# A change to a kernel

A Trainium2 kernel in raw Bass. Each change is traced through the code before it is run; then its result is given, and at the end why.

## The inputs

From the reference program:

~~~python
D_MODEL = 1024
BATCH = 1
SEQ = 1024
DEPTH = 1
DEC_BATCH = 1
DEC_SEQ = 512
PAST_LEN = 128
D_MIX = D_MODEL
HEAD_DIM = 64
CONV_W = 3 * D_MIX // 8
FOURIER_W = D_MIX // 4
SGU_W = D_MIX - CONV_W - FOURIER_W
CONV_HEADS = CONV_W // HEAD_DIM
FOURIER_GROUPS = FOURIER_W // HEAD_DIM
SGU_HEADS = SGU_W // HEAD_DIM
CONV_K = 3
CHUNK = 128
IN_W = 3 * CONV_W + FOURIER_W + 2 * SGU_W
SPLITS = (CONV_W, 2 * CONV_W, 3 * CONV_W, 3 * CONV_W + FOURIER_W, 3 * CONV_W + FOURIER_W + SGU_W)
N_EXPERTS = 16
CAPACITY_FACTOR = 2
D_EXPERT = D_MODEL
N_MOD = 6
EPS = 1e-6
kernel_name = 'hybrid_parallel_conv_fourier_sgu_ec_moe_encoder'
_drawn_inputs = setup_inputs
def setup_inputs(seed: int = 0) -> dict:
    key = jax.random.key(seed)
    ks = jax.random.split(key, 24)
    nrm = jax.random.normal
    f32 = jnp.float32
    return {
        'x_prompt': nrm(ks[0], (BATCH, SEQ, D_MODEL), f32),
        'x_sample': nrm(ks[1], (DEC_BATCH, DEC_SEQ, D_MODEL), f32),
        'c_prompt': nrm(ks[2], (BATCH, D_MODEL), f32),
        'c_sample': nrm(ks[3], (DEC_BATCH, D_MODEL), f32),
        'w_ada': nrm(ks[4], (DEPTH, D_MODEL, N_MOD * D_MODEL), f32) * (0.5 * D_MODEL ** -0.5),
        'b_ada': nrm(ks[5], (DEPTH, N_MOD * D_MODEL), f32) * 0.02,
        'g_mix': 1.0 + 0.02 * nrm(ks[6], (DEPTH, D_MODEL), f32),
        'w_in': nrm(ks[7], (DEPTH, D_MODEL, IN_W), f32) * D_MODEL ** -0.5,
        'conv_w': nrm(ks[8], (DEPTH, CONV_K, CONV_W), f32) * CONV_K ** -0.5,
        'g_sgu': 1.0 + 0.02 * nrm(ks[9], (DEPTH, SGU_W), f32),
        'w_spatial': nrm(ks[10], (DEPTH, SGU_HEADS, CHUNK, CHUNK), f32) * CHUNK ** -0.5,
        'b_spatial': 1.0 + 0.02 * nrm(ks[11], (DEPTH, SGU_HEADS, CHUNK), f32),
        'g_grp': 1.0 + 0.02 * nrm(ks[12], (DEPTH, D_MIX), f32),
        'w_out': nrm(ks[13], (DEPTH, D_MIX, D_MODEL), f32) * D_MIX ** -0.5,
        'g_ffn': 1.0 + 0.02 * nrm(ks[14], (DEPTH, D_MODEL), f32),
        'w_router': nrm(ks[15], (DEPTH, D_MODEL, N_EXPERTS), f32) * D_MODEL ** -0.5,
        'w_gate': nrm(ks[16], (DEPTH, N_EXPERTS, D_MODEL, D_EXPERT), f32) * D_MODEL ** -0.5,
        'w_up': nrm(ks[17], (DEPTH, N_EXPERTS, D_MODEL, D_EXPERT), f32) * D_MODEL ** -0.5,
        'w_down': nrm(ks[18], (DEPTH, N_EXPERTS, D_EXPERT, D_MODEL), f32) * D_EXPERT ** -0.5,
        'g_final': 1.0 + 0.02 * nrm(ks[19], (D_MODEL,), f32),
    }
def setup_inputs(seed=0):
    import zlib
    import numpy as np
    out = dict(_drawn_inputs(seed))
    spreads = {}
    factors = {'g_mix': 5.952,
     'g_sgu': 8.0,
     'b_spatial': 8.0,
     'g_grp': 8.0,
     'g_ffn': 8.0,
     'g_final': 2.829}
    for name, (base, spread) in spreads.items():
        noise = np.random.default_rng([zlib.crc32(name.encode()), seed]).standard_normal(out[name].shape)
        drawn = base * np.exp(spread * noise) if base else spread * noise
        out[name] = __import__('jax').numpy.asarray(drawn.astype(out[name].dtype))
    for name, factor in factors.items():
        out[name] = (out[name] * factor).astype(out[name].dtype)
    return out
~~~

## The kernel

This version passes the check below. Parts that the changes do not touch are left out, as marked.

~~~python
import numpy as np
import concourse.bass as bass
from concourse import mybir
P = 128
D = 1024
KB = D // P
W = (1024, 512)
BASE = (0, W[0])
TOK = sum(W)
NT = TOK // P
GT = 4
GW = GT * P
NG = tuple(w // GW for w in W)
TL = tuple(w // P for w in W)
T0 = (0, TL[0])
# ... lines 16 to 18 left out
COL = {"zb": 0, "zc": CONV_W, "za": 2 * CONV_W, "zf": 3 * CONV_W, "zu": 3 * CONV_W + FOUR_W,
       "zv": 3 * CONV_W + FOUR_W + SGU_W}
EPS = 1e-6
NE = 16
# ... lines 23 to 27 left out
RS, SR = 3, 4
# ... lines 29 to 35 left out
F32, F32R, U32 = mybir.dt.float32, mybir.dt.float32r, mybir.dt.uint32
ACT = mybir.ActivationFunctionType
# ... lines 38 to 54 stand in the diff
    out, blocks, ada = [], 0, 0
    for name in order:
        step = (name[:-1], int(name[-1]))
        out.append(step)
        if step[0] in COL:
            blocks += 1
# ... lines 61 to 65 left out
def weight_stream():
    out = []
    for s in range(2):
        for kind, i in z_steps(s):
            if kind == "ada":
                out.append(("ada", i))
            elif kind in COL:
                out.append(("wi", s, kind, i))
# ... lines 74 to 81 stand in the diff
def bank_events():
    events = []
# ... lines 84 to 87 left out
    def job(*key):
        opened(*key)
        filled(*key)
# ... lines 91 to 94 left out
        for half in range(2):
# ... lines 96 to 102 left out
    for kind, i in FIRST:
# ... lines 104 to 106 left out
    for kind, i in FIRST:
# ... lines 108 to 111 left out
    for kind, i in FIRST:
        filled(kind, 0, i, 0)
    x_blocks(0, 1, 6, 8)
    for kind, i in FIRST:
        filled(kind, 0, i, 1)
    for s in range(2):
        for n, (kind, i) in enumerate(z_steps(s)):
# ... lines 119 to 141 left out
            for what, t in ROUTER.get(n, ()) if s else ():
# ... lines 143 to 146 left out
                if what == "logits":
                    job("lg", 0, t)
            if s and n == AFF_STEP:
                for g in range(NG[0]):
                    job("aff", 0, g)
        for name in ("even", "odd"):
            for fb in range(2):
# ... lines 154 to 160 stand in the diff
            if t >= 3:
                job("lt", s, t - 3)
            if s and t == IDX_TILE:
                job("idx", 0)
            for k in NORMS:
                for h in range(2):
# ... lines 167 to 172 stand in the diff
                job("lg", s, t - 2)
        if s == 0:
# ... lines 175 to 191 left out
def drainer_of(key):
# ... lines 193 to 195 left out
    if name == "ssq":
        return "dve_sums"
    if name in ("hT", "h2T"):
        return "act" if key[3] % 2 == 0 else "dve"
    if name == "ab":
# ... lines 201 to 207 stand in the diff
    home, before, user, now_open, left = {}, {}, {}, set(), {b: -1 for b in range(8)}
    last_ada = max(n for n, (what, key) in enumerate(events) if key in ADA_HALF)
    for n, (what, key) in enumerate(events):
# ... lines 211 to 238 left out
def encoder_kernel(nc, a, y_p, y_s):
    K = 1024
# ... lines 241 to 243 left out
    def pair(name, offsets, shape, dt=F32):
        return [at(f"{name}{s}", offsets[s] * K, shape(W[s]), dt) for s in range(2)]
# ... lines 246 to 253 left out
    wo = at("wo", 96 * K, [KB, 2, D], F32R)
    xg = pair("xg", (128, 0), lambda w: [w // GW, GT, D])
# ... lines 256 to 264 stand in the diff
    ada_w = at("ada_w", 0, [2, 2, GT, D])
    v = pair("v", (156, 162), lambda w: [w // P, SGU_W])
    AB = pair("AB", (168, 168), lambda w: [w // (2 * P), 2, 2, 2, P])
    SQ = [pair(f"SQ{k}_", o, lambda w: [w]) for k, o in enumerate(((164, 166), (176, 172), (156, 162)))]
    sqt = [pair(f"sqt{k}_", o, lambda w: [w]) for k, o in enumerate(((160, 164), (180, 174), (160, 164)))]
# ... lines 270 to 273 left out
    shf_b = at("shf_b", 168 * K, [D])
    gsf_b = at("gsf_b", 172 * K, [D])
# ... lines 276 to 278 left out
    x2 = at("x2", 72 * K, [2, D])
    h2 = at("h2", 80 * K, [GT, D])
# ... lines 281 to 307 left out
    def small(name, shape, dt=F32):
        t = at(name, top[0], shape, dt)
        n = 4
        for x in shape:
            n *= x
        top[0] += (n + 31) // 32 * 32
        return t
# ... lines 315 to 320 stand in the diff
    gsm = small("gsm", [2, 2, 2, 2])
    ssx = small("ssx", [NT])
    rsx = small("rsx", [NT])
    ssv = small("ssv", [NT])
    rsy = small("rsy", [NT, 3])
    ss2 = small("ss2", [NT])
    rs2 = small("rs2", [NT])
# ... lines 328 to 335 left out
    rowg = small("rowg", [2, NE], U32)
    halfrow = small("halfrow", [1])
# ... lines 338 to 340 left out
    icur = small("icur", [2], U32)
# ... lines 342 to 351 left out
    def sems(*names):
        return [sem(n) for n in names]
# ... lines 354 to 357 left out
    home, before = bank_plan(events)
# ... lines 359 to 367 left out
    def wait_filled(eng, *key):
        eng.wait_ge(bank_filled, index[key] + 1)
    def wait_drained(eng, *key):
        eng.wait_ge(drained[drainer[key]], nth[key])
    def bank(*key):
        return ps[:, home[key], :]
# ... lines 374 to 409 left out
    rows_in, small_in, wsp_in, bsp_in = sems("rows_in", "small_in", "wsp_in", "bsp_in")
    brow_in, brow_zero = sems("brow_in", "brow_zero")
    ada_in = [sem(f"ada_in{i}") for i in range(2 * KB)]
    x_in = [sem(f"x_in{i}") for i in range(3)]
    gtm_in, ffn_in, gtf_in = sems("gtm_in", "ffn_in", "gtf_in")
# ... lines 415 to 418 left out
    gfin_in, fin_in, fin_out = sem("gfin_in"), [sem(f"fin_in{i}") for i in range(NT)], sem("fin_out")
    xe_in, scattered = sems("xe_in", "scattered")
    sp_tick, pool_tick = sems("sp_tick", "pool_tick")
    dve_step, act_step = sems("dve_step", "act_step")
# ... lines 423 to 432 stand in the diff
    t_filled, t_hi, t_lo = sems("t_filled", "t_hi", "t_lo")
    gu_filled, lo_copied, gu_summed = sems("gu_filled", "lo_copied", "gu_summed")
    silu_done, hid_done, hid_hi, hid_lo = sems("silu_done", "hid_done", "hid_hi", "hid_lo")
    d_used, ysl_copied, ye_sum, ye_ready, ye_free = sems("d_used", "ysl_copied", "ye_sum", "ye_ready", "ye_free")
    gate_cur, idx_cur = sems("gate_cur", "idx_cur")
    ssf_ready, var_f, std_f, rsf_ready, fin_ready = sems("ssf_ready", "var_f", "std_f", "rsf_ready", "fin_ready")
    accg_in, rows_sum, ssr_ready, var_r, std_r, rows_ready, rows_out, root_set = sems(
        "accg_in", "rows_sum", "ssr_ready", "var_r", "std_r", "rows_ready", "rows_out", "root_set")
    x_of = (a["x_prompt"][0], a["x_sample"][0])
    seq_of = [0] * TL[0] + [1] * TL[1]
    def x_rows(tt):
        s = seq_of[tt]
        return x_of[s][P * (tt - T0[s]):P * (tt - T0[s] + 1), :]
# ... lines 446 to 461 left out
    with nc.Block() as block:
        @block.sync
        def _(sp):
# ... lines 465 to 470 left out
            def load_stream(n):
# ... lines 472 to 489 left out
                elif c[0] == "wi":
                    col = COL[c[2]] + P * c[3]
# ... lines 492 to 520 left out
            for s in range(2):
# ... lines 522 to 530 left out
                wait_filled(sp, "ssq", s, 1)
                sp.dma_start(gsf_b[:, :], mod_d[s:s + 1, 4 * D:5 * D].to_broadcast([P, D])).then_inc(ffn_in, 16)
# ... lines 533 to 542 left out
                for t in range(TL[s]):
                    tt = T0[s] + t
                    if s == 0 and t == GT:
# ... lines 546 to 552 stand in the diff
                    sp.dma_start(acc_d[P * tt:P * (tt + 1), :], x2[:, tt % 2, :]).then_inc(x2_out[tt % 2], 16)
                    sp.dma_start(h2_d[P * tt:P * (tt + 1), :], h2[:, tt % GT, :]).then_inc(h2_out[tt % GT], 16)
# ... lines 555 to 577 left out
            for tt in range(NT):
                sp.wait_ge(fin_ready, tt + 1)
                sp.dma_start(out_rows(tt), fin[tt][:, :]).then_inc(fin_out, 16)
            sp.wait_ge(fin_out, 16 * NT)
            sp.wait_ge(rows_out, 32)
# ... lines 583 to 588 stand in the diff
            pool.wait_ge(brow_zero, 2)
            for s in range(2):
# ... lines 591 to 606 left out
            def gather(e, copies):
                pool.tensor_copy(icur[:, :], rowg[:, :, bass.ds(e, 1)].rearrange("p a b -> p (a b)")
                                 ).then_inc(idx_cur, 1)
                pool.wait_ge(idx_cur, copies)
                pool.sem_inc(pool_tick, 1)
                pool.indirect_dma_start(xe[:, 0, :], None, h2_d, bass.IndirectOffsetOnAxis(ap=icur[:, 0:1], axis=0)
                                        ).then_inc(xe_in, 16)
                pool.indirect_dma_start(xe[:, 1, 0:D // 2], None, h2_half,
                                        bass.IndirectOffsetOnAxis(ap=icur[:, 1:2], axis=0)).then_inc(xe_in, 16)
            def scatter(e, copies):
                pool.tensor_copy(iscat[:, :], rowid[:, :, bass.ds(e, 1)].rearrange("p a b -> p (a b)")
                                 ).then_inc(idx_cur, 1)
                pool.wait_ge(idx_cur, copies)
                pool.wait_ge(ye_ready, e * 3 + 3)
                pool.sem_inc(pool_tick, 1)
                pool.indirect_dma_start(acc_d, bass.IndirectOffsetOnAxis(ap=iscat[:, 0:1], axis=0), ye[:, 0, :],
                                        None, compute_op=ALU.add).then_inc(scattered, 16)
                pool.indirect_dma_start(acc_d, bass.IndirectOffsetOnAxis(ap=iscat[0:CAP_S, 1:2], axis=0),
                                        ye[0:CAP_S, 1, :], None, compute_op=ALU.add).then_inc(scattered, 16)
                pool.wait_ge(scattered, e * 32 + 32)
                pool.nop().then_inc(ye_free, 1)
            pool.wait_ge(routed, 3)
            wait_filled(pool, "out", 1, TL[1] - 1, 1, 1)
            for i in range(GT):
                pool.wait_ge(h2_out[i], 16 * TL[0] // GT)
            pool.tensor_copy(icur[:, 0:1], rowg[:, 0, 0:1]).then_inc(idx_cur, 1)
# ... lines 633 to 640 stand in the diff
                pool.wait_ge(h2_out[i], 16 * NT // GT)
            pool.nop().then_inc(ye_free, 1)
# ... lines 643 to 648 stand in the diff
                scatter(e, e * 2 + 4)
            pool.tensor_copy(iscat[:, :], rowid[:, :, NE - 1:NE].rearrange("p a b -> p (a b)")).then_inc(idx_cur, 1)
            pool.wait_ge(gu_filled, NE * FB)
            pool.wait_ge(idx_cur, NE * 2 + 1)
            pool.indirect_dma_start(accg[:, 0, :], None, acc_d, bass.IndirectOffsetOnAxis(ap=iscat[:, 0:1], axis=0)
                                    ).then_inc(accg_in, 16)
            pool.indirect_dma_start(accg[0:CAP_S, 1, :], None, acc_d,
                                    bass.IndirectOffsetOnAxis(ap=iscat[0:CAP_S, 1:2], axis=0)).then_inc(accg_in, 16)
            pool.wait_ge(fin_out, 16 * NT)
# ... lines 658 to 664 left out
        def _(act):
            n_step, n_split = [0], [0]
            def step(ins):
                ins.then_inc(act_step, 1)
                n_step[0] += 1
            def after_step():
                act.wait_ge(act_step, n_step[0])
            def drain(ins, *key):
                assert drainer[key] == "act"
                ins.then_inc(drained["act"], 1)
            def split_hi(c):
                n = raw_n[c]
# ... lines 677 to 682 stand in the diff
                        wait_filled(act, "ssq", 0, 2)
                else:
# ... lines 685 to 687 left out
                act.activation(dst, wraw[:, n % RS, :], ACT.Copy).then_inc(ws_hi, 1)
# ... lines 689 to 715 left out
            def hT_drains(s, g, pairs):
                act.wait_ge(gsm_ready, 2 if pairs.stop <= 2 else 4)
                cols = slice(GW * g, GW * (g + 1))
                for i in pairs:
# ... lines 720 to 724 left out
                    step(act.activation(tmp, bank("hT", s, g, 2 * i), ACT.Identity, bias=shift_of(s, 2 * i),
                                        scale=scale_of(s, 2 * i)))
# ... lines 727 to 738 left out
            def squares(s, k, blocks):
                for b in blocks:
                    n = b - BLOCKS[k][0]
                    if n or k == 0:
                        act.wait_ge(sq_added, 5 * s + {(2, 1): 0, (2, 2): 1, (0, 0): 2, (0, 1): 2, (0, 2): 3, (1, 1): 4}[k, n])
                    act.activation((sqt if n else SQ)[k][s][:, :], Y[s][:, b, :], ACT.Square).then_inc(sq_done, 1)
# ... lines 745 to 748 left out
            def mixers(s):
# ... lines 750 to 753 left out
                for g in range(NG[s]):
                    cols = slice(GW * g, GW * (g + 1))
                    for kind, i in FIRST:
                        wait_filled(act, kind, s, i, g)
                        drain(act.activation(zfT[s][:, i, cols], bank(kind, s, i, g), ACT.Copy), kind, s, i, g)
                for n, (kind, i) in enumerate(z_steps(s)):
                    if kind in COL:
                        split_ahead(("wi", s, kind, i))
                    if (kind, i) == ("zc", 0):
                        act.wait_ge(var_v, s + 1)
                        r = ssv[:, T0[s]:T0[s] + TL[s]]
                        act.activation(r, r, ACT.Sqrt).then_inc(std_v, 1)
# ... lines 766 to 768 left out
                    for g in range(NG[s]):
                        cols = slice(GW * g, GW * (g + 1))
# ... lines 771 to 778 stand in the diff
                                act.wait_ge(x2_out[0], 16 * TL[0] // 2)
                                act.wait_ge(x2_out[1], 16 * TL[0] // 2)
                            drain(act.activation(Y[s][:, 5 + i, cols], bank("zu", s, i, g), ACT.Gelu_apprx_tanh),
                                  "zu", s, i, g)
                        if kind == "zv":
                            m = NG[s] * i + g
                            wait_filled(act, "zv", s, i, g)
                            if m >= 2:
# ... lines 787 to 792 stand in the diff
                        for c in range(TL[s] // 2):
                            wait_filled(act, "ab", s, c, 0)
                            drain(act.activation(AB[s][:, c, 1, :, :, :].rearrange("p a b c -> p (a b c)"),
                                                 bank("ab", s, c, 0), ACT.Copy), "ab", s, c, 0)
                    if (kind, i) == ("zb", 0):
                        wait_drained(act, "sv", s, 2, NG[s] - 1)
                        squares(s, 2, BLOCKS[2])
                    if (kind, i) == ("za", 1):
                        wait_drained(act, "zb", s, 0, NG[s] - 1)
# ... lines 802 to 804 left out
                    if (kind, i) == ("za", 2):
                        wait_drained(act, "zb", s, 1, NG[s] - 1)
# ... lines 807 to 809 left out
            def y_split_hi(s, blocks):
                for b in blocks:
                    act.activation(Yhl[s][:, :, b, 0, :], Y[s][:, b, :].rearrange("p (g n) -> p g n", n=GW), ACT.Copy,
                                   scale=VT[:, V_GGRP + b:V_GGRP + b + 1]).then_inc(y_hi, 1)
            def mixers_end(s):
                half = W[s] // 2
                def w_out_hi(n):
                    if s == 0:
                        split_next(n)
# ... lines 819 to 825 stand in the diff
                    for i in range(2):
                        act.wait_ge(mod_out[i], 32 * N_ADA // 2)
                for fb in range(2):
                    wait_filled(act, "even", s, fb)
                    drain(act.activation(Y[s][:, 3 + fb, half:2 * half].rearrange("p (k q) -> p q k", q=2),
                                         bank("even", s, fb)[:, 0:half].rearrange("p (q k) -> p q k", q=2), ACT.Copy),
                          "even", s, fb)
                w_out_hi(3)
                for fb in range(2):
# ... lines 835 to 842 stand in the diff
                wait_h2t_free(act, s, t)
                drain(act.activation(h2T[:, 0:GT, :].rearrange("p b n -> p (b n)"), bank("h2T", s, t, 0), ACT.Copy),
                      "h2T", s, t, 0)
            def lg_drain(s, t):
                wait_filled(act, "lg", s, t)
# ... lines 848 to 853 stand in the diff
                        h2T_drain(s, t - 2)
                    for h in range(2):
                        wait_filled(act, "out", s, t, NORMS[0], h)
# ... lines 857 to 861 left out
                        drain(act.activation(x2[:, tt % 2, GW * h:GW * (h + 1)], bank("out", s, t, NORMS[0], h), ACT.Copy,
                                             scale=rsy[:, tt, NORMS[0]:NORMS[0] + 1]), "out", s, t, NORMS[0], h)
# ... lines 864 to 872 left out
                    act.wait_ge(x2_ready, tt + 1)
                    if t >= GT:
# ... lines 875 to 882 stand in the diff
                        split_next(2)
                if s:
# ... lines 885 to 977 left out
        def _(pe):
# ... lines 979 to 1047 left out
            def w_in_block(s, kind, i):
# ... lines 1049 to 1051 left out
                for k in range(KB):
                    cols = slice(P * k, P * (k + 1))
# ... lines 1054 to 1103 left out
            def square_sums(s, k):
                pe.wait_ge(sq_added, 5 * s + {2: 2, 0: 4, 1: 5}[k])
                pe.wait_ge(ones_set, 1)
                out = open_bank("ssq", s, k)
                for t in range(TL[s]):
                    ins = pe.matmul(out[:, t:t + 1], SQ[k][s][:, P * t:P * (t + 1)], ones[:, :], start=True, stop=True)
                fill(ins, "ssq", s, k)
# ... lines 1111 to 1142 left out
            def w_out_tile(s, t):
                tile = slice(P * (t % GT), P * (t % GT + 1))
                for k in NORMS:
                    blocks = BLOCKS[k]
                    out = [open_bank("out", s, t, k, h) for h in range(2)]
                    if t == 0:
                        pe.wait_ge(y_lo, KB * s + (6, 8, 3)[k])
                        if s == 0:
                            pe.wait_ge(ws_lo, max(split_n["wo", b] for b in blocks) + 1)
                    for b in blocks:
                        for y, w in ((0, 0), (0, 1), (1, 0)):
                            for h in range(2):
                                last = b == blocks[-1] and y == 1
                                ins = mm(out[h], Yhl[s][:, t // GT, b, y, tile], wo[:, b, w, GW * h:GW * (h + 1)],
# ... lines 1157 to 1165 stand in the diff
                        tr = pe.transpose(out[:, P * b:P * (b + 1)], h2[:, t % GT, col:col + P], ident[:, :])
                    fill(tr, "h2T", s, t, half)
            def router_logits(s, t):
                out = open_bank("lg", s, t)
# ... lines 1170 to 1176 left out
            def router_tokens(s, t):
                out = open_bank("lt", s, t)
                wait_drained(pe, "lg", s, t)
# ... lines 1180 to 1222 left out
            z_first(0, 1, 2)
            z_first(0, 1, 3)
# ... lines 1225 to 1231 stand in the diff
                    if t >= 3:
                        router_tokens(s, t - 3)
                    if s and t == IDX_TILE:
# ... lines 1235 to 1255 left out
            def tokens(e):
                pe.wait_ge(xe_in, e * 32 + 32)
                for k in range(4):
                    for i in range(2):
                        cols = slice(P * (k + 4 * i), P * (k + 4 * i + 1))
# ... lines 1261 to 1320 left out
        def _(dve):
            n_step, n_split = [0], [0]
            def step(ins):
                ins.then_inc(dve_step, 1)
                n_step[0] += 1
            def after_step():
                dve.wait_ge(dve_step, n_step[0])
            def drain(ins, *key):
                ins.then_inc(drained[drainer[key]], 1)
# ... lines 1330 to 1344 left out
            for j in (2, 3):
                after_step()
                ins = dve.tensor_tensor(sel[:, :], sel[:, :], ident[:, 32 * j:32 * j + NE], ALU.add)
# ... lines 1348 to 1350 left out
            def ada_drain(n):
                cols = stage_r[:, n % 2, :]
# ... lines 1353 to 1356 left out
            def x_norm(s, g):
# ... lines 1358 to 1364 left out
                for t in range(GT):
                    x = xg[s][:, g, t, :]
                    dve.tensor_scalar(x, x, rsx[:, tt + t:tt + t + 1], None, ALU.mult).then_inc(xn_ready, 1)
            def hT_drains(s, g, pairs):
                cols = slice(GW * g, GW * (g + 1))
                for i in pairs:
# ... lines 1371 to 1373 left out
                    dve.tensor_scalar(tmp, bank("hT", s, g, b), scale_of(s, b), shift_of(s, b),
                                      ALU.mult, ALU.add).then_inc(ht_mod, 1)
                    wait_drained(dve, "hT", s, g, b - 1)
                    dve.tensor_tensor(hT[s][:, 1, b - 1, cols], ht_a[s][n % 2][:, :],
                                      hT[s][:, 0, b - 1, cols].bitcast(F32), ALU.subtract).then_inc(hT_lo, 1)
                    dve.wait_ge(hT_hi, n + 1)
                    drain(dve.tensor_tensor(hT[s][:, 1, b, cols], tmp, hT[s][:, 0, b, cols].bitcast(F32),
# ... lines 1381 to 1392 stand in the diff
                for t in range(TL[s]):
                    if t:
                        after_step()
                    step(dve.tensor_tensor_reduce(vjunk[s][:, :], v[s][:, t, :], v[s][:, t, :], 1.0, 0.0, ALU.mult,
                                                  ALU.add, r[:, t:t + 1]))
                after_step()
# ... lines 1399 to 1407 stand in the diff
                for t in range(TL[s]):
                    dve.tensor_scalar(v[s][:, t, :], v[s][:, t, :], r[:, t:t + 1], None, ALU.mult).then_inc(v_ready, 1)
            def ab_drains(s):
                for c in range(TL[s] // 2):
                    both = [AB[s][:, c, q, :, :, :].rearrange("p a b c -> p (a b c)") for q in range(2)]
                    wait_filled(dve, "ab", s, c, 1)
                    wait_drained(dve, "ab", s, c, 0)
                    step(dve.tensor_tensor(both[0], both[1], bank("ab", s, c, 1), ALU.add))
                    after_step()
                    drain(dve.tensor_tensor(both[1], both[1], bank("ab", s, c, 1), ALU.subtract), "ab", s, c, 1)
            def add_square(s, n):
                k, need = ((2, 2), (2, 3), (0, 5), (0, 6), (1, 8))[n]
                dve.wait_ge(sq_done, KB * s + need)
                if n:
                    dve.wait_ge(sq_added, 5 * s + n)
                dve.tensor_tensor(SQ[k][s][:, :], SQ[k][s][:, :], sqt[k][s][:, :], ALU.add).then_inc(sq_added, 1)
# ... lines 1424 to 1426 left out
                drain(dve.tensor_scalar(rsy[:, tiles, k], bank("ssq", s, k)[:, 0:TL[s]],
                                        1.0 / (CONV_W, FOUR_W, SGU_W)[k], EPS, ALU.mult, ALU.add), "ssq", s, k)
# ... lines 1429 to 1434 left out
            def mixers(s, between):
# ... lines 1436 to 1439 left out
                for n, (kind, i) in enumerate(z_steps(s)):
# ... lines 1441 to 1448 left out
                    if (kind, i) == ("zc", 2):
                        rs_inverse(s, 2)
                    for g in range(NG[s]):
                        cols = slice(GW * g, GW * (g + 1))
# ... lines 1453 to 1469 stand in the diff
                                dve.wait_ge(h2_out[j], 16 * TL[0] // GT)
                        v_sums(s)
                    if kind == "za":
                        wait_drained(dve, "za", s, i, NG[s] - 1)
# ... lines 1474 to 1484 left out
            def gating(s):
                dve.wait_ge(bsp_in, 16 * N_SGU)
                for i in range(3):
                    for g in range(NG[s]):
                        cols = slice(GW * g, GW * (g + 1))
# ... lines 1490 to 1498 left out
                        wait_drained(dve, "zu", s, i, g)
                        drain(dve.tensor_tensor(Y[s][:, 5 + i, cols], Y[s][:, 5 + i, cols], svt[:, :], ALU.mult),
                              "sv", s, i, g)
            n_y = [0]
            def y_split_lo(s, blocks):
                for b in blocks:
                    n_y[0] += 1
                    dve.wait_ge(y_hi, n_y[0])
                    dve.scalar_tensor_tensor(out=Yhl[s][:, :, b, 1, :],
                                             in0=Y[s][:, b, :].rearrange("p (g n) -> p g n", n=GW),
                                             scalar=VT[:, V_GGRP + b:V_GGRP + b + 1],
                                             in1=Yhl[s][:, :, b, 0, :].bitcast(F32), op0=ALU.mult, op1=ALU.subtract
                                             ).then_inc(y_lo, 1)
            def mixers_end(s):
                half = W[s] // 2
                def w_out_lo(n):
# ... lines 1515 to 1526 stand in the diff
                    o = bank("odd", s, fb)[:, 0:half].rearrange("p (q k) -> p q k", q=2)
                    e = Y[s][:, 3 + fb, half:2 * half].rearrange("p (k q) -> p q k", q=2)
# ... lines 1529 to 1538 stand in the diff
                wait_h2t_free(dve, s, t)
                drain(dve.tensor_copy(h2T[:, GT:KB, :].rearrange("p b n -> p (b n)"), bank("h2T", s, t, 1)),
                      "h2T", s, t, 1)
            def lt_drain(s, t):
                wait_filled(dve, "lt", s, t)
                drain(dve.tensor_copy(L[s][:, t, :], bank("lt", s, t)[:, 0:NE]), "lt", s, t)
            def residual(s):
                dve.wait_ge(gtm_in, 16 * (s + 1))
                for t in range(TL[s]):
# ... lines 1548 to 1554 left out
                    for k, before in zip(NORMS[1:], NORMS):
# ... lines 1556 to 1558 left out
                        for h in range(2):
# ... lines 1560 to 1562 left out
                            drain(dve.scalar_tensor_tensor(out=o, in0=bank("out", s, t, k, h),
# ... lines 1564 to 1568 left out
                    wait_drained(dve, "out", s, t, NORMS[2], 1)
# ... lines 1570 to 1572 left out
                    after_step()
                    dve.tensor_tensor(o, o, xr[:, tt % 2, :], ALU.add).then_inc(x2_ready, 1)
                    if t == 0:
                        dve.wait_ge(ffn_in, 48 * (s + 1))
# ... lines 1577 to 1596 stand in the diff
                        split_next(2)
                if s:
# ... lines 1599 to 1638 left out
            def topk_end(s):
                cap = CAPS[s]
                first, second = slice(0, NE), slice(HALF_AT, HALF_AT + NE)
                v0, i0, other, where = vals[first, 0:cap], idxf[first, 0:cap], merge_v[first, 0:cap], merge_i[first, 0:cap]
                after_step()
                step(dve.tensor_copy(other, vals[second, 0:cap][:, ::-1]))
                step(dve.tensor_scalar(where, idxu[second, 0:cap][:, ::-1], float(W[s] // 2), None, ALU.add))
                step(dve.tensor_copy(i0, idxu[first, 0:cap]))
                after_step()
                step(dve.tensor_tensor(merge_m[first, 0:cap], v0, other, ALU.is_ge))
                step(dve.tensor_tensor(i0, i0, where, ALU.subtract))
                after_step()
                step(dve.tensor_tensor(v0, v0, other, ALU.max))
                step(dve.tensor_tensor(i0, i0, merge_m[first, 0:cap], ALU.mult))
                after_step()
                ins = dve.tensor_tensor(i0, i0, where, ALU.add)
                if s:
                    step(ins)
                    after_step()
                    ins = dve.tensor_copy(idxf[0:NE, CAP_S:2 * CAP_S], idxf[0:NE, 0:CAP_S])
# ... lines 1659 to 1671 stand in the diff
                if s:
                    dve.tensor_scalar(rowg[:, 1, :], bank("idx", 1)[:, NE:2 * NE], 2.0, halfrow[:, 0:1], ALU.mult, ALU.add
                                      ).then_inc(routed, 1)
                else:
                    dve.tensor_copy(rowg[:, 0, :], bank("idx", 0)[:, NE:2 * NE]).then_inc(routed, 1)
                if s:
                    dve.tensor_copy(rowy[0:cap, :], bank("idx", 1)[0:cap, 2 * NE - 1:2 * NE]).then_inc(routed, 1)
                dve.wait_ge(routed, 7 if s else 3)
                drain(dve.memset(tick[:, 0:1], 0.0), "idx", s)
                wait_drained(dve, "idx", s)
            def mod_drain(half):
                dve.wait_ge(brow_in, 16 * 6)
                wait_filled(dve, "adam", half)
                drain(dve.tensor_tensor(stage_m[:, half, :], ada_bank("adam", half), brow_m[:, half, :], ALU.add),
# ... lines 1686 to 1753 left out
            def outputs(e):
# ... lines 1755 to 1759 left out
                for n in range(2):
                    cols = slice(GW * n, GW * (n + 1))
# ... lines 1762 to 1809 left out
            def last_outputs():
# ... lines 1811 to 1820 left out
                for n in range(2):
                    cols = slice(GW * n, GW * (n + 1))
# ... lines 1823 to 1863 left out
~~~

## The check

Each version is built for the chip and then run in the instruction-level simulator with its race detector on. The run must end, and the outputs must be finite and agree with the reference within bounds. A version can fail by a data race, a semaphore race, a deadlock, NaN or inf, wrong values, a read of memory that it has not written, or a refusal by the build. The simulator fills memory that was never written with NaN and refuses most reads of bytes that still belong to an earlier tile. The race detector takes semaphore waits and drains, with what follows from them, as order. Queue order serves between TensorE's matmuls and transposes, except in the row-tile case below; on another engine it does not order a compute instruction's write after an earlier compute instruction's read, whatever the distance. It also counts as data races, when nothing orders them, two engines on one PSUM bank and 32-partition quadrant, reads included; two matmuls from different row tiles of one tiling mode into one bank and quadrant; and two Pool instructions in which different Q7 cores both read or both write the same 16 partitions, the cores being counted from each operand's start partition. A wait on an engine's compute instruction covers its earlier compute instructions. Most reads of SBUF or PSUM bytes last written under another tensor's name are refused, padding included.

## Change 1, to the kernel above

~~~diff
--- before.py
+++ after.py
@@ -38,17 +38,17 @@
 ALU = mybir.AluOpType
 AX = mybir.AxisListType
 V_C, V_GMIX, V_GGRP, V_CONV, V_GSGU, V_N = 0, 16, 24, 32, 41, 44
-IDX_TILE = 1
+IDX_TILE = 2
 HALF_AT = 32
 NORMS = (2, 0, 1)
 BLOCKS = (range(0, 3), range(3, 5), range(5, 8))
 SPLIT_ORDER = [b for k in NORMS for b in BLOCKS[k]]
-ROUTER = {2: (("tokens", 5), ("blocks", 6)), 3: (("logits", 6),), 4: (("tokens", 6), ("blocks", 7)), 6: (("logits", 7),),
-          8: (("tokens", 7),)}
-SOFTMAX_STEP, AFF_STEP = 8, 10
-ROUNDS = {11: 2, 12: 2, 14: 1, 15: 2, 16: 2, 17: 1, 19: 2, 20: 2, 21: 1, 22: 1}
+ROUTER = {2: (("tokens", 5), ("blocks", 6)), 3: (("logits", 6),), 4: (("tokens", 6), ("blocks", 7)), 5: (("logits", 7),),
+          6: (("tokens", 7),)}
+SOFTMAX_STEP, AFF_STEP = 6, 8
+ROUNDS = {9: 1, 10: 2, 11: 2, 12: 2, 14: 2, 15: 2, 16: 2, 17: 1, 19: 1, 20: 1}
 FIRST = (("zf", 0), ("zf", 1))
-WO_AHEAD = {("zb", 1): 6, ("zc", 2): 7}
+WO_AHEAD = {("zb", 0): 5, ("zb", 1): 6, ("zc", 2): 7}
 def z_steps(s):
     order = ["zf0", "zf1", "zv0", "ab0", "zv1", "vt0", "zv2", "vt1", "zu0", "vt2", "zu1", "zu2", "zc0", "sv0", "za0", "zb0",
              "zc1", "za1", "ssq2", "zb1", "zc2", "za2", "zb2"]
@@ -74,8 +74,8 @@
                 if s == 0 and (kind, i) in WO_AHEAD:
                     out.append(("wo", WO_AHEAD[kind, i]))
         if s == 0:
-            out += [("dft", 0, 0), ("dft", 0, 1), ("wo", 5), ("dft", 0, 2), ("dft", 0, 3)]
-            out += [("wo", b) for b in (0, 1, 2, 3, 4)]
+            out += [("dft", 0, 0), ("dft", 0, 1), ("dft", 0, 2), ("wo", 0), ("dft", 0, 3)]
+            out += [("wo", b) for b in (1, 2, 3, 4)]
         else:
             out += [("dft", 1, m) for m in range(TL[1] // 2)]
     return out
@@ -154,7 +154,6 @@
                 opened(name, s, fb)
             for fb in range(2):
                 filled(name, s, fb)
-        job("ssq", s, 0)
         for t in range(TL[s]):
             if t >= 2:
                 router_blocks(s, t - 2)
@@ -167,6 +166,8 @@
                     opened("out", s, t, k, h)
                 for h in range(2):
                     filled("out", s, t, k, h)
+                if t == 0 and k == NORMS[0]:
+                    job("ssq", s, 0)
             if t == 0:
                 job("ssq", s, 1)
             if t >= 2:
@@ -201,7 +202,7 @@
         return "dve" if key[3] else "act"
     if name == "out":
         return "act" if key[3] == NORMS[0] else "dve"
-    return "act" if name in ("zc", "zf", "zu", "zv", "lg", "even") else "dve"
+    return "act" if name in ("zc", "zf", "zu", "zv", "vt", "lg", "even") else "dve"
 ADA_HALF = {("adam", 0): 0, ("mod", 0): 1, ("adam", 1): 0, ("mod", 1): 1, ("ada", 0): 0, ("ada", 1): 1, ("ada", 2): 0,
             ("ada", 3): 1}
 def bank_plan(events):
@@ -256,9 +257,8 @@
     ht_a = [[at(f"ht_a{s}{n}", o * K, [GW]) for n, o in enumerate(offs)] for s, offs in enumerate(((160, 162), (176, 178)))]
     ht_d = [[at(f"ht_d{s}{n}", o * K, [GW]) for n, o in enumerate(offs)] for s, offs in enumerate(((164, 166), (196, 162)))]
     xjunk = pair("xjunk", (168, 16), lambda w: [D])
-    zc_sb = pair("zc_sb", (128, 88), lambda w: [w])
-    a_pad = pair("a_pad", (132, 90), lambda w: [w + 2])
-    cv = pair("cv", (137, 93), lambda w: [w])
+    zca = pair("zca", (128, 88), lambda w: [w])
+    cv = pair("cv", (132, 90), lambda w: [w])
     zfT = pair("zfT", (142, 80), lambda w: [2, w])
     vF = pair("vF", (150, 84), lambda w: [2, GW])
     vjunk = pair("vjunk", (132, 90), lambda w: [SGU_W])
@@ -315,6 +315,7 @@
     silw = small("silw", [KB, 32])
     ident = small("ident_sb", [P])
     ones = small("ones", [1])
+    eps = small("eps", [1])
     VT = small("VT", [V_N])
     silc = small("silc", [16])
     modT = small("modT", [2, 2, 4, 2])
@@ -423,10 +424,10 @@
     ones_set, silw_zero, silc_ready, silw_ready = sems("ones_set", "silw_zero", "silc_ready", "silw_ready")
     ssx_ready, var_x, std_x, xn_ready = sems("ssx_ready", "var_x", "std_x", "xn_ready")
     gsm_ready, ht_mod, hT_hi, hT_lo = sems("gsm_ready", "ht_mod", "hT_hi", "hT_lo")
-    var_v, std_v, v_ready, pads_set = sems("var_v", "std_v", "v_ready", "pads_set")
+    var_v, std_v, v_ready, conv_done = sems("var_v", "std_v", "v_ready", "conv_done")
     y_hi, y_lo, sq_done, sq_added, std_y, rsy_ready = sems("y_hi", "y_lo", "sq_done", "sq_added", "std_y", "rsy_ready")
-    gsf_ready, x2_ready, ss2_ready, var_2, std_2, h2_ready = sems(
-        "gsf_ready", "x2_ready", "ss2_ready", "var_2", "std_2", "h2_ready")
+    gsf_ready, x2_ready, ss2_ready, std_2, h2_ready, h2_first = sems(
+        "gsf_ready", "x2_ready", "ss2_ready", "std_2", "h2_ready", "h2_first")
     sel_ready, wrt_in, exp_in, exp_out, aff_ready, topk_ready, routed = sems(
         "sel_ready", "wrt_in", "exp_in", "exp_out", "aff_ready", "topk_ready", "routed")
     w_hi, w_split = sems("w_hi", "w_split")
@@ -546,7 +547,7 @@
                         wait_filled(sp, "out", 0, GT - 1, 1, 1)
                         load_x(1, 0)
                     if s == 0 and t == TL[0] - 1:
-                        for n in range(2):
+                        for n in range(RS):
                             load_stream(n_next[0])
                             n_next[0] += 1
                     sp.wait_ge(h2_ready, tt + 1)
@@ -583,6 +584,7 @@
         @block.gpsimd
         def _(pool):
             pool.memset(ones[:, :], 1.0).then_inc(ones_set, 1)
+            pool.memset(eps[:, :], EPS).then_inc(ones_set, 1)
             pool.memset(silw[:, :, :], 0.0).then_inc(silw_zero, 1)
             pool.memset(brow_m[:, :, :], 0.0).then_inc(brow_zero, 1)
             pool.memset(brow_r[:, :, :], 0.0).then_inc(brow_zero, 1)
@@ -633,8 +635,6 @@
             pool.wait_ge(idx_cur, 1)
             pool.indirect_dma_start(xe[:, 0, :], None, h2_d[0:W[0], :],
                                     bass.IndirectOffsetOnAxis(ap=icur[:, 0:1], axis=0)).then_inc(xe_in, 16)
-            pool.wait_ge(routed, 7)
-            pool.tensor_copy(icur[:, 1:2], rowg[:, 1, 0:1]).then_inc(idx_cur, 1)
             for i in range(2):
                 pool.wait_ge(x2_out[i], 16 * NT // 2)
             for i in range(GT):
@@ -643,6 +643,7 @@
             pool.wait_ge(idx_cur, 2)
             pool.indirect_dma_start(xe[:, 1, 0:D // 2], None, h2_half,
                                     bass.IndirectOffsetOnAxis(ap=icur[:, 1:2], axis=0)).then_inc(xe_in, 16)
+            pool.wait_ge(routed, 7)
             with pool.Fori(0, NE - 1) as e:
                 pool.wait_ge(t_filled, e * 4 + 4)
                 gather(e + 1, e * 2 + 3)
@@ -677,6 +678,8 @@
                 act.wait_ge(ws_in[n % RS], 16 * (n // RS + 1))
                 if c[0] == "wo":
                     dst = wo[:, c[1], 0, :]
+                    if c[1] == 5:
+                        wait_filled(act, "ab", 0, TL[0] // 2 - 1, 1)
                     if c[1] == 6:
                         wait_filled(act, "vt", 0, 2, NG[0] - 1)
                     if c[1] == 7:
@@ -771,8 +774,8 @@
                         if kind == "zc":
                             wait_filled(act, "zc", s, i, g)
                             if i:
-                                wait_drained(act, "za", s, i - 1, g)
-                            drain(act.activation(zc_sb[s][:, cols], bank("zc", s, i, g), ACT.Copy), "zc", s, i, g)
+                                act.wait_ge(conv_done, 3 * s + i)
+                            drain(act.activation(zca[s][:, cols], bank("zc", s, i, g), ACT.Copy), "zc", s, i, g)
                         if kind == "zu":
                             wait_filled(act, "zu", s, i, g)
                             if s and not i and not g:
@@ -787,6 +790,13 @@
                                 wait_filled(act, "vt", s, (m - 2) // NG[s], (m - 2) % NG[s])
                             drain(act.activation(vF[s][:, m % 2, :], bank("zv", s, i, g), ACT.Gelu_apprx_tanh),
                                   "zv", s, i, g)
+                        if kind == "vt":
+                            wait_filled(act, "vt", s, i, g)
+                            if s and not i:
+                                act.wait_ge(h2_ready, T0[1])
+                            drain(act.activation(v[s][:, GT * g:GT * (g + 1), P * i:P * (i + 1)],
+                                                 bank("vt", s, i, g).rearrange("p (a n) -> p a n", a=GT), ACT.Copy),
+                                  "vt", s, i, g)
                     if kind == "ab":
                         if s:
                             act.wait_ge(h2_ready, T0[1])
@@ -819,7 +829,6 @@
                 wait_filled(act, "zb", s, 2, NG[s] - 1)
                 y_split_hi(s, range(5, KB))
                 wait_drained(act, "zb", s, 2, NG[s] - 1)
-                w_out_hi(1)
                 y_split_hi(s, range(3))
                 squares(s, 0, (2,))
                 if s == 0:
@@ -835,8 +844,8 @@
                     wait_drained(act, "odd", s, fb)
                     y_split_hi(s, [3 + fb])
                 w_out_hi(2)
+                squares(s, 1, BLOCKS[1])
                 rs_root(s, 0)
-                squares(s, 1, BLOCKS[1])
                 act.wait_ge(rsy_ready, 3 * s + 1)
             def h2T_drain(s, t):
                 wait_filled(act, "h2T", s, t, 0)
@@ -848,6 +857,7 @@
                 wait_lgt_free(act, s, t)
                 drain(act.activation(lgT[:, :], bank("lg", s, t)[:, 0:P], ACT.Copy), "lg", s, t)
             def residual(s):
+                act.wait_ge(ones_set, 2)
                 for t in range(TL[s]):
                     tt = T0[s] + t
                     if t >= 2:
@@ -875,8 +885,9 @@
                         act.wait_ge(h2_out[tt % GT], 16 * (tt // GT))
                     act.activation(h2[:, tt % GT, :], x2[:, tt % 2, :], ACT.Square, accum_out=ss2[:, tt:tt + 1]
                                    ).then_inc(ss2_ready, 1)
-                    act.wait_ge(var_2, tt + 1)
-                    act.activation(rs2[:, tt:tt + 1], rs2[:, tt:tt + 1], ACT.Sqrt).then_inc(std_2, 1)
+                    act.wait_ge(ss2_ready, tt + 1)
+                    act.activation(rs2[:, tt:tt + 1], ss2[:, tt:tt + 1], ACT.Sqrt, bias=eps[:, :], scale=1.0 / D
+                                   ).then_inc(std_2, 1)
                     if s == 0 and t == GT + 1:
                         x_stats(1, 0)
                     if s == 0 and t == GT + 2:
@@ -1157,9 +1168,14 @@
                                          b == blocks[0] and y == w == 0, last)
                                 if last:
                                     fill(ins, "out", s, t, k, h)
+                    if t == 0 and k == NORMS[0]:
+                        square_sums(s, 0)
             def router_blocks(s, t):
-                pe.wait_ge(h2_ready, T0[s] + t + 1)
                 for half in range(2):
+                    if T0[s] + t == NT - 1 and half == 0:
+                        pe.wait_ge(h2_first, 1)
+                    else:
+                        pe.wait_ge(h2_ready, T0[s] + t + 1)
                     out = open_bank("h2T", s, t, half)
                     for b in range(GT):
                         col = P * (GT * half + b)
@@ -1225,7 +1241,6 @@
             for s in range(2):
                 mixers(s)
                 sequence_dft(s)
-                square_sums(s, 0)
                 for t in range(TL[s]):
                     if t >= 2:
                         router_blocks(s, t - 2)
@@ -1381,12 +1396,15 @@
                                             ALU.subtract), "hT", s, g, b)
             def convolution(s, i):
                 w = [VT[:, V_CONV + 3 * k + i:V_CONV + 3 * k + i + 1] for k in range(3)]
-                step(dve.tensor_scalar(cv[s][:, :], a_pad[s][:, 1:1 + W[s]], w[1], None, ALU.mult))
-                for k in (0, 2):
-                    after_step()
-                    step(dve.scalar_tensor_tensor(out=cv[s][:, :], in0=a_pad[s][:, k:k + W[s]], scalar=w[k],
-                                                  in1=cv[s][:, :], op0=ALU.mult, op1=ALU.add))
+                w_, a_, out = W[s], zca[s], cv[s]
+                step(dve.tensor_scalar(out[:, :], a_[:, :], w[1], None, ALU.mult))
                 after_step()
+                step(dve.scalar_tensor_tensor(out=out[:, 1:w_], in0=a_[:, 0:w_ - 1], scalar=w[0], in1=out[:, 1:w_],
+                                              op0=ALU.mult, op1=ALU.add))
+                after_step()
+                dve.scalar_tensor_tensor(out=out[:, 0:w_ - 1], in0=a_[:, 1:w_], scalar=w[2], in1=out[:, 0:w_ - 1],
+                                         op0=ALU.mult, op1=ALU.add).then_inc(conv_done, 1)
+                dve.wait_ge(conv_done, 3 * s + i + 1)
             def v_sums(s):
                 r = ssv[:, T0[s]:T0[s] + TL[s]]
                 wait_drained(dve, "vt", s, 2, NG[s] - 1)
@@ -1399,9 +1417,6 @@
                 dve.tensor_scalar(r, r, 1.0 / SGU_W, EPS, ALU.mult, ALU.add).then_inc(var_v, 1)
             def v_norm(s):
                 r = ssv[:, T0[s]:T0[s] + TL[s]]
-                for n, col in enumerate((0, W[s] + 1)):
-                    dve.memset(a_pad[s][:, col:col + 1], 0.0).then_inc(pads_set, 1)
-                dve.wait_ge(pads_set, 2 * (s + 1))
                 dve.wait_ge(std_v, s + 1)
                 step(dve.reciprocal(r, r))
                 after_step()
@@ -1453,17 +1468,12 @@
                         if kind == "za":
                             wait_filled(dve, "za", s, i, g)
                             wait_drained(dve, "zc", s, i, g)
-                            drain(dve.tensor_tensor(a_pad[s][:, 1 + GW * g:1 + GW * (g + 1)], bank("za", s, i, g),
-                                                    zc_sb[s][:, cols], ALU.mult), "za", s, i, g)
+                            drain(dve.tensor_tensor(zca[s][:, cols], bank("za", s, i, g), zca[s][:, cols], ALU.mult),
+                                  "za", s, i, g)
                         if kind == "zb":
                             wait_filled(dve, "zb", s, i, g)
                             drain(dve.tensor_tensor(Y[s][:, i, cols], bank("zb", s, i, g), cv[s][:, cols], ALU.mult),
                                   "zb", s, i, g)
-                        if kind == "vt":
-                            wait_filled(dve, "vt", s, i, g)
-                            drain(dve.tensor_copy(v[s][:, GT * g:GT * (g + 1), P * i:P * (i + 1)],
-                                                  bank("vt", s, i, g).rearrange("p (a n) -> p a n", a=GT)),
-                                  "vt", s, i, g)
                     if (kind, i) == ("vt", 2):
                         if s:
                             for j in range(2, GT):
@@ -1515,12 +1525,9 @@
                     if s == 0:
                         split_next(n)
                 y_split_lo(s, range(5, KB))
-                w_out_lo(1)
                 y_split_lo(s, range(3))
                 add_square(s, 3)
-                if s:
-                    topk_end(0)
-                w_out_lo(3)
+                w_out_lo(2)
                 for fb in range(2):
                     wait_filled(dve, "odd", s, fb)
                     wait_drained(dve, "even", s, fb)
@@ -1529,10 +1536,11 @@
                     step(dve.tensor_tensor(Y[s][:, 3 + fb, 0:half].rearrange("p (k q) -> p q k", q=2), o, e, ALU.add))
                     after_step()
                     drain(dve.tensor_tensor(e, e, o, ALU.subtract), "odd", s, fb)
+                w_out_lo(1)
                 y_split_lo(s, (3, 4))
                 w_out_lo(2)
+                add_square(s, 4)
                 rs_var(s, 0)
-                add_square(s, 4)
                 rs_inverse(s, 0)
             def h2T_drain(s, t):
                 wait_filled(dve, "h2T", s, t, 1)
@@ -1577,20 +1585,23 @@
                         dve.scalar_tensor_tensor(out=gsf_b[:, :], in0=gsf_b[:, :], scalar=1.0, in1=gffn_b[:, :],
                                                  op0=ALU.add, op1=ALU.mult).then_inc(gsf_ready, 1)
                         dve.wait_ge(gsf_ready, s + 1)
+                    if s and t == 0:
+                        topk_end(0)
                     if s and t == TL[1] - 1:
                         h2T_drain(1, t - 1)
                         lt_drain(1, t - 2)
                     r = rs2[:, tt:tt + 1]
-                    dve.wait_ge(ss2_ready, tt + 1)
-                    dve.tensor_scalar(r, ss2[:, tt:tt + 1], 1.0 / D, EPS, ALU.mult, ALU.add).then_inc(var_2, 1)
                     dve.wait_ge(std_2, tt + 1)
                     step(dve.reciprocal(r, r))
                     after_step()
-                    hh = h2[:, tt % GT, :]
-                    step(dve.scalar_tensor_tensor(out=hh, in0=x2[:, tt % 2, :], scalar=r, in1=gsf_b[:, :],
-                                                  op0=ALU.mult, op1=ALU.mult))
-                    after_step()
-                    dve.tensor_tensor(hh, hh, shf_b[:, :], ALU.add).then_inc(h2_ready, 1)
+                    parts = 2 if tt == NT - 1 else 1
+                    for n in range(parts):
+                        cols = slice(D // parts * n, D // parts * (n + 1))
+                        hh = h2[:, tt % GT, cols]
+                        step(dve.scalar_tensor_tensor(out=hh, in0=x2[:, tt % 2, cols], scalar=r, in1=gsf_b[:, cols],
+                                                      op0=ALU.mult, op1=ALU.mult))
+                        after_step()
+                        dve.tensor_tensor(hh, hh, shf_b[:, cols], ALU.add).then_inc(h2_first if n + 1 < parts else h2_ready, 1)
                     if s == 0 and t == GT + 1:
                         x_norm(1, 0)
                     if s == 0 and t == GT + 2:
@@ -1659,13 +1670,16 @@
                 ins.then_inc(topk_ready, 1)
             def chosen(s):
                 cap = CAPS[s]
-                wait_filled(dve, "idx", s)
                 if s:
                     step(dve.memset(halfrow[0:CAP_S, :], float(2 * BASE[s])))
                     step(dve.memset(halfrow[CAP_S:P, :], float(2 * BASE[s] + 1)))
                     step(dve.memset(gates[cap:P, s, :], 0.0))
                     step(dve.memset(rowid[cap:P, s, :], 0))
                     after_step()
+                wait_filled(dve, "idx", s)
+                if s:
+                    dve.tensor_scalar(icur[:, 1:2], bank("idx", 1)[:, NE:NE + 1], 2.0, halfrow[:, 0:1], ALU.mult, ALU.add
+                                      ).then_inc(idx_cur, 1)
                 dve.tensor_copy(gates[0:cap, s, :], bank("idx", s)[0:cap, 0:NE]).then_inc(routed, 1)
                 dve.tensor_scalar(rowid[0:cap, s, :], bank("idx", s)[0:cap, NE:2 * NE], float(BASE[s]), None, ALU.add
                                   ).then_inc(routed, 1)
~~~

### Trace

1. The hunks, in order.
 - Constants: IDX_TILE 1→2, new `ROUTER`, `SOFTMAX_STEP`, `AFF_STEP`, `ROUNDS`, and wo 5 moved ahead to ("zb",0).
 - Stream: wo 5 leaves the tail, and wo 0 goes before dft 3.
 - Events: `ssq s 0` comes after the first out group.
 - Drainer: vt moves to ACT.
 - Buffers: `zca` replaces `zc_sb`/`a_pad`, cv moves to 132K/90K, `eps` is new.
 - Semaphores: `conv_done`, `h2_first` in; `pads_set`, `var_2` out.
 - SP: RS loads instead of 2.
 - Pool: eps memset; the icur column 1 copy is gone and `routed` 7 is waited later.
 - ACT: guard for wo 5, zc wait, vt drain, split counts, squares before root, Sqrt with eps.
 - PE: `square_sums(s, 0)` moved, `h2_first` wait.
 - DVE: convolution, pads, za in place, vt drain gone, split counts, topk_end(0) later, last h2 tile in two parts, `chosen` writes icur column 1 and increments `idx_cur`.

2. ROUNDS. Old sum 2+2+1+2+2+1+2+2+1+1 = 16. New sum 1+2+2+2+2+2+2+1+1+1 = 16. The count is kept. Logits 7 at step 5 follow blocks 7 at step 4, and tokens 7 come at 6, the softmax step, as tokens 7 and softmax shared step 8 before. The first rounds at 9 follow aff at 8. Buffers of the rounds are in left-out lines.

3. Stream and split counts. The tail of s=0 holds wo 0..4: five raw blocks. ACT does `w_out_hi(3)` and `w_out_hi(2)`: 5. DVE does 2+1+2 = 5. The split order near the end is wo7, za2, zb2, wo0, wo1, wo2, wo3, wo4. With RS = 3, wo0 takes dft 0's slot, wo1 dft 2's, wo2 wo0's, wo3 dft 3's and wo4 wo1's, so wo2 in hi(3) needs wo0's lo, done in `w_out_lo(2)` before the odd drains; wo3 needs the odd fill; wo4 needs wo1's lo, in the same call as wo0's. No cycle.

4. wo 5 occupies 96K + 5·8K = 136K..144K. Old cv at 137K would collide; new cv is 132K..136K. zfT[0] starts at 142K and is read for ab. The guard `wait_filled(act, "ab", 0, TL[0] // 2 - 1, 1)` is the last ab chunk, 3. The DVE lo half follows the ACT hi. wo 4 at 128K..136K covers zca and cv, but it is split after `wait_drained(act, "odd", s, fb)`, which DVE reaches after all zb drains. Closed.

5. Convolution. zca[0] is 128K..132K and cv[0] 132K..136K; for s=1, 88K..90K and 90K..92K. The taps: out[1:w] takes a[0:w-1] with w[0], out[0:w-1] takes a[1:w] with w[2]. The zero pads are thereby reproduced, and out[0] and out[w-1] come from the first operation. Every later write of cv waits on the earlier one by after_step. ACT refills zca for i=1 after `conv_done` 3s+1, which the last DVE reader of zca increments. For i=2 it is 3s+2. For s=1, i=0, zca[1] lies in h2 slot 2. ACT waits `var_v` at ("zc", 0), and var_v follows DVE's waits on h2_out 2 and 3. Closed.

6. vt on ACT. `wait_filled(act, "vt", ...)` precedes it, PSUM is read by an fp32 Copy, legal for ScalarE. The wait for vt(0,0) inside zv1 is on PE's fill, not on ACT's own drain, so it makes no self-wait. v_sums waits `wait_drained(dve, "vt", s, 2, NG[s] - 1)`, which now follows ACT's counter and covers the earlier drains. For s=1, h2_ready 8 is waited before v[1]. The nth table is in left-out lines.

7. ssq 0. PE does out(s,0,2), needing y_lo 8s+3, then waits sq_added 5s+4. DVE gives that by `add_square(s, 3)` before its odd work. ACT waits rsy_ready before draining out, but PE does not need that drain for ssq 0 unless the bank plan reuses an out bank; two of eight are held. The squares of k=1 need sq_added 5s+4 only, already issued. add_square(4) needs sq_done 8s+8, which ACT now issues before its root. No cycle.

8. eps and rs2. Pool writes eps with a second `ones_set` increment; ACT waits 2. ACT waits its own ss2_ready before Sqrt, and DVE waits std_2 before the reciprocal and before overwriting h2. The formula ss2/D + EPS is unchanged. Closed.

9. Last tile. PE half 0 reads columns 0..511, which `h2_first` covers; half 1 waits h2_ready 12. SP waits h2_ready 12 too. Closed.

10. topk_end(0) now runs in residual(1) at t = 0. PE asks for idx 0 at t = 2, after router_blocks(1,0), which needs h2_ready 9, itself after topk_end(0). No cycle from the printed lines.

11. `icur` and `idx_cur`. Bytes first: DVE writes column 1, Pool writes column 0, and the gather of column 0 reads only column 0. The gather of column 1 follows `pool.wait_ge(idx_cur, 2)`, which needs both writers. Later `gather` copies read rowg after routed 7. The total remains 2, so e·2+3 in the loop still fits. The data are covered.

12. Is the first wait unambiguous? Pool issues `pool.tensor_copy(icur[:, 0:1], ...).then_inc(idx_cur, 1)` and then `pool.wait_ge(idx_cur, 1)`. Before the change all increments of idx_cur came from Pool, so value 1 meant this copy. Now DVE issues `dve.tensor_scalar(icur[:, 1:2], ...).then_inc(idx_cur, 1)` in `chosen(1)`. Before its copy Pool waits routed 3 (from chosen(0)), the last out fill, and h2_out ≥ 32 for each slot. All of those can hold well before or after chosen(1). DVE's instruction waits only for the fill of idx 1 and its own steps; no printed line makes it wait on Pool's copy or on Pool's wait.

13. So two schedules exist. If Pool is quick, its copy brings 1. If Pool is late, DVE brings 1 first, the wait passes, and the gather may read icur column 0 while Pool's copy is in flight. The Trainium skill's GPSIMD page says that consecutive Pool instructions are not a barrier between Q7 cores and asks for a wait on the producer's completion semaphore between them; this wait no longer names its producer. One thing could still order them: PE making idx 1 only after xe_in 16. Its order there is in left-out lines; the printed `tokens` waits the full e·32+32, which itself needs the second gather and so DVE's increment, hence it cannot precede idx 1.

14. SP's three loads at t = 7: raws 64, 65, 66 go to slots 1, 2, 0, held by zf0, zf1 and zv0 of s=1, and each waits for the lo split of the block it replaces. No fault in the printed lines.

15. Weighing. Slots, counts, conv, banks and drains close on printed lines. The one open fault is idx_cur with two unordered incrementing engines under a wait for 1. It is a matter of order rather than timing, so a detector would report it even when Pool wins. The possible data race on icur column 0 is its consequence. The forecast is a semaphore race, with a residual chance that left-out lines order the two.

Verdict before the run: it fails with a semaphore race (chance of passing: 21 in 100).

### Result

The version failed with a semaphore race.

~~~text
SemaphoreRace: DVE (I-6658) increments semaphore 227:idx_cur from 1 to 2 and is not ordered after Pool (I-649)'s wait for it >= 1, which can be met by Pool (I-646) (incremented it to 1) and also by this update: on hardware the wait may pass after either.
~~~

## Trying a fix

Steps 12 and 13 found this fault: Pool I-646 is the column 0 copy, I-649 its `pool.wait_ge(idx_cur, 1)`, and DVE I-6658 the column 1 write in `chosen(1)`, with semaphore 227. DVE's increment must be ordered after Pool's; the total must stay 2.

~~~diff
--- before.py
+++ after.py
@@ -1679,4 +1679,5 @@
                 wait_filled(dve, "idx", s)
                 if s:
+                    dve.wait_ge(idx_cur, 1)
                     dve.tensor_scalar(icur[:, 1:2], bank("idx", 1)[:, NE:NE + 1], 2.0, halfrow[:, 0:1], ALU.mult, ALU.add
                                       ).then_inc(idx_cur, 1)
~~~

DVE now increments only after Pool's copy brought 1, so the wait for 1 has one possible source and later counts stay. Pool's copy needs `routed` 3, the last out fill and the first eight h2 stores, none of which needs `chosen(1)`, so no cycle appears. The remaining risk is a hidden fault: `ye_free` and the second gather no longer follow `routed` 7, and their buffers' earlier users are partly left out. Chance of passing: 82 in 100.

The patched version passed the check.

The pass confirms that `dve.wait_ge(idx_cur, 1)` orders DVE's increment after the one Pool's wait counts, with no deadlock; it was not run on a chip. It cures the fault, giving up only DVE's freedom to run ahead of Pool's copy. The cause's two "must" claims are too strong: a separate semaphore for DVE, which Pool waits on before the gather of column 1, with Pool's later thresholds on `idx_cur` lowered by one, would also serve.

## Why change 1 failed

For a wait for at least a count, an increment that it did not count is safe when ordered after the wait, or after the increments that it counted. The checker's message applies the rule: neither order held here. Before the change every increment of `idx_cur` came from Pool, in its program order. The wait for 2 was sound, because it needs both increments.

Whether a chip is exposed too if Pool falls far enough behind, this run does not show. The Trainium skill's GPSIMD page makes a wait on the producer's completion the needed order.

The trace in hindsight. Step 12 decided it, by asking which engines could bring `idx_cur` to 1; step 13 drew the two schedules. Their conclusion holds, but one sentence of step 12 is wrong: Pool's conditions cannot all first hold after `chosen(1)`. `routed` 3 is waited for by DVE itself in `chosen(0)`, and PE fills the last `out` bank before `idx` 1. What stays open is when Pool runs its copy after those conditions are met. Step 5 is loose on the edges: `out[:, 0]` and `out[:, w_ - 1]` start from the first operation, but each also receives one more tap, `w[2]` and `w[0]` respectively. Recounted: `16 * TL[0] // GT` is 32, the rounds sum to 16 before and after, and 17 `wi`, 8 `wo`, 32 `ada` and 4 `dft` blocks make raws 0 to 60, so the loads at t = 7, raws 64 to 66, fall in the slots of the first three `wi` blocks of s=1. The result settles the doubt in step 13 whether PE orders idx 1 after the first gather: the checker found no such order. Steps 2, 3, 6, 7 and 14 leaned partly on left-out lines; the pass of the patched version bears out their closures in the simulator. It also shows no fault from letting `ye_free` and the second gather run before `routed` 7.

To carry over. When a change lets another engine increment a semaphore, check every lower threshold waited on there: the final total can stay right while an earlier wait no longer names its producer. The new increment is safe for such a wait if it is ordered after the wait, or after the increments that the wait counts.
